# A change to a kernel

A Trainium2 kernel in raw Bass. Each change is traced through the code before it is run; then its result is given, and at the end why.

## The inputs

From the reference program:

~~~python
D_MODEL = 1024
BATCH = 1
SEQ = 512
DEPTH = 2
PLE_DIM = 256
HEAD_DIM = 64
N_Q_HEADS = 16
N_KV_HEADS = 4
Q_PER_KV = N_Q_HEADS // N_KV_HEADS
WINDOW = 128
BLOCK = 128
ROPE_THETA = 10000.0
ATT_Q = N_Q_HEADS * HEAD_DIM
ATT_KV = N_KV_HEADS * HEAD_DIM
RW_HEADS = 16
RW_HEAD = 64
RW_DIM = RW_HEADS * RW_HEAD
DECAY_RANK = 64
ICLR_RANK = 64
GATE_RANK = 160
RW_SHIFT_COLS = 3 * RW_DIM + DECAY_RANK + ICLR_RANK + GATE_RANK
D_IN = ATT_Q + 2 * ATT_KV + RW_SHIFT_COLS + 2 * D_MODEL
FFN_DIM = 2816
CONV_W = 3
NORM_EPS = 1e-6
GN_EPS = 64e-5
GRID_W = 64
CTX_LEN = 256
N_MIXERS = 3
Q_BLOCK = 128
ROPE_BASE = 10000.0
DIFF_DH = 64
DIFF_HEADS = D_MODEL // (2 * DIFF_DH)
GQA_DH = 128
GQA_HEADS = D_MODEL // GQA_DH
GQA_KV_HEADS = max(GQA_HEADS // 4, 1)
GQA_GROUP = GQA_HEADS // GQA_KV_HEADS
GLA_HEADS = 4
GLA_DK = D_MODEL // 2
GLA_DV = D_MODEL
GLA_DK_H = GLA_DK // GLA_HEADS
GLA_DV_H = GLA_DV // GLA_HEADS
GLA_GATE_RANK = 16
GLA_TAU = 16.0
GLA_CHUNK = 64
def setup_inputs(seed=0):
    out = dict(first_inputs(seed))
    for name, value in second_inputs(seed + 1).items():
        if name != "x":
            out[name + "_2"] = value
    return out
def setup_inputs(seed=0):
    import zlib
    import numpy as np
    out = dict(_drawn_inputs(seed))
    spreads = {}
    factors = {'att_sinks': 4.557,
     'rw_gn_b': 5.147,
     'conv_b': 4.876,
     'ctx_2': 3.694,
     'ada_b_2': 8.0,
     'norm1_g_2': 8.0,
     'norm2_g_2': 8.0,
     'diff_q_norm_2': 8.0,
     'diff_k_norm_2': 8.0,
     'diff_lambda_q1_2': 64.0,
     'diff_lambda_k1_2': 64.0,
     'diff_lambda_q2_2': 8.0,
     'diff_lambda_k2_2': 8.0,
     'diff_subln_2': 8.0,
     'gqa_q_norm_2': 8.0,
     'gqa_k_norm_2': 8.0}
    for name, (base, spread) in spreads.items():
        noise = np.random.default_rng([zlib.crc32(name.encode()), seed]).standard_normal(out[name].shape)
        drawn = base * np.exp(spread * noise) if base else spread * noise
        out[name] = jnp.asarray(drawn.astype(out[name].dtype))
    for name, factor in factors.items():
        out[name] = (out[name] * factor).astype(out[name].dtype)
    return out
~~~

## The kernel

This version passes the check below. Parts that the changes do not touch are left out, as marked.

~~~python
from contextlib import ExitStack
import numpy as np
import concourse.bass as bass
import concourse.mybir as mybir
F32 = mybir.dt.float32
F32R = mybir.dt.float32r
I32 = mybir.dt.int32
ALU = mybir.AluOpType
ACT = mybir.ActivationFunctionType
AX_X = mybir.AxisListType.X
ET = mybir.EngineType
P = 128
D = 1024
DT = D // P
S = 512
# ... lines 16 to 20 left out
FT = FFN // P
NQH, NKVH, HD = 16, 4, 64
CH = 64
NCH = S // CH
# ... lines 25 to 29 left out
PIECE = 8
SLOTS = 4
N_HYB = 64 + 16 + 16 + 128 + 24 + 192 + 8 + 16 + 128 + 64 + 16 * FT + 8 * FT + 80
TURN = PIECE * SLOTS
# ... lines 34 to 53 left out
CONST = {}
_at = 0
for _n, _w in (("ident", 128), ("ones_d", 128), ("ones_128", 128), ("blk", 128), ("blk_64", 128),
# ... lines 57 to 59 left out
    CONST[_n] = _at
    _at += _w
NCONST = _at
# ... lines 63 to 65 left out
class Counter:
    def __init__(self, k, name):
        self.k, self.name = k, name
        self.sem = k.nc.alloc_semaphore(name)
        self.const = 0
        k.counters.append(self)
    def now(self):
        return (self, self.const, tuple((lp, self.k.per.get((lp.name, self.name), 0)) for lp in self.k.loops))
class Engine:
    def __init__(self, k, eng, name, chain=True):
        self.k, self.eng, self.name, self.chain = k, eng, name, chain
        self.done = Counter(k, f"{name}_done")
        self.tick = k.nc.alloc_semaphore(f"{name}_tick")
        self.seen = {}
    def wait(self, *marks):
        regs, consts = [], []
        for m in marks:
            if m is None:
                continue
            if isinstance(m, list):
                for x in m:
                    self.wait(x)
                continue
            c, const, coefs = m
            open_ = []
            for lp, per in coefs:
                if lp.open:
                    if per:
                        open_.append((lp, per))
                else:
                    const += per * (lp.n - 1)
            if const <= 0 and not open_:
                continue
            key = (c.name, tuple(lp.name for lp, _ in open_))
            if self.seen.get(key, -1) >= const:
                continue
            self.seen[key] = const
            (regs if open_ else consts).append((c, const, open_))
        for c, const, open_ in regs:
            v = const
            for lp, per in open_:
                v = lp.var * per + v
            self.eng.wait_ge(c.sem, v)
            self.eng.sem_inc(self.tick, 1)
        for c, const, _ in consts:
            self.eng.wait_ge(c.sem, const)
    def do(self, fn, *args, w=(), **kw):
        if self.chain:
            self.wait(self.done.now())
        self.wait(*w) if isinstance(w, (list, tuple)) and not (len(w) == 3 and isinstance(w[0], Counter)) else self.wait(w)
        self.done.const += 1
        fn(*args, **kw).then_inc(self.done.sem, 1)
        return self.done.now()
    def dma(self, counter, dst, src, w=()):
        self.wait(*w) if isinstance(w, (list, tuple)) and not (len(w) == 3 and isinstance(w[0], Counter)) else self.wait(w)
        self.eng.dma_start(dst, src).then_inc(counter.sem, 16)
        counter.const += 16
        return counter.now()
class Kit:
# ... lines 125 to 133 left out
    def fence(self):
        marks = [e.done.now() for e in self.engines]
        for e in self.engines:
            e.wait(*[m for m in marks if m[0] is not e.done or e.chain])
    def note(self, name, mark):
        self.counted[("note", name)] = (mark[0].name, mark[1] - self.start[mark[0].name])
    def before(self, name):
# ... lines 141 to 147 left out
        now = c.now()
        return (c, const, now[2])
    def loop(self, name, n, body, fenced=True):
        start = {c.name: c.const for c in self.counters}
        self.start = start
        with self.nc.Fori(0, n, engines=(ET.PE, ET.Activation, ET.DVE, ET.Pool)) as i:
            lp = Loop(name, n, i)
            self.loops.append(lp)
            for e in self.engines:
                e.seen = {}
            if fenced:
                self.fence()
            body(i)
        self.loops.pop()
        lp.open = False
        for c in self.counters:
            one = c.const - start.get(c.name, 0)
            self.counted[(name, c.name)] = one
            c.const = start.get(c.name, 0) + one * n
        for e in self.engines:
            e.seen = {}
        self.fence()
def program(nc, a, per, probe=None):
    k = Kit(nc, per)
    pe, act, dve, pool = k.pe, k.act, k.dve, k.pool
    V, A, G, T = nc.vector, nc.scalar, nc.gpsimd, nc.tensor
    ring = nc.alloc_sbuf_tensor("ring", [P, TURN, P], F32)
    big = nc.alloc_sbuf_tensor("big", [P, 44160], F32)
    con = nc.alloc_sbuf_tensor("con", [P, NCONST], F32)
    tab = nc.alloc_sbuf_tensor("tab", [P, 2, S], F32)
    par = nc.alloc_sbuf_tensor("par", [P, max(NC1, NC2)], F32)
    sml = nc.alloc_sbuf_tensor("sml", [P, 640], F32)
# ... lines 180 to 185 stand in the diff
        v = big[:, at:at + n]
        if len(shape) == 2:
            return v.rearrange("p (a b) -> p a b", b=shape[1])
        if len(shape) == 3:
            return v.rearrange("p (a b c) -> p a b c", b=shape[1], c=shape[2])
        return v
    rounded = {}
    def region_r(at, n, width):
        assert at + n * width <= 44160
        out = []
        for o in range(at, at + n * width, width):
            if (o, width) not in rounded:
                rounded[o, width] = nc.alloc_sbuf_tensor_at(f"rounded{o}_{width}", [P, width], F32R,
                                                            offset=nc.lookup_mloc(big).addr + 4 * o)
            out.append(rounded[o, width][:])
        return out
    X = region(0, DT, T2)
    def c_(name, w=None):
        return con[:, CONST[name]:CONST[name] + (w or 128)]
    def p1(name, j=0, w=1):
        return par[:, COLS1[name] + j:COLS1[name] + j + w]
    def p2(name, j=0, w=1):
        return par[:, COLS2[name] + j:COLS2[name] + j + w]
    full = [Counter(k, f"w_full{s}") for s in range(SLOTS)]
    freed = Counter(k, "w_freed")
# ... lines 211 to 214 left out
    with nc.sync.Fori(1, n_pieces // SLOTS) as turn:
        for s in range(SLOTS):
            nc.sync.wait_ge(freed.sem, turn * SLOTS + (s - SLOTS + 2))
            nc.sync.sem_inc(sp_tick, 1)
            nc.sync.dma_start(ring[:, s * PIECE:(s + 1) * PIECE, :],
                              a["w"][bass.ds(turn * SLOTS + s, 1)].rearrange("a p t c -> p (a t) c")
# ... lines 221 to 223 left out
    def w_tiles(n=1):
        at = Stream.pos % TURN
        first = at % PIECE == 0
        assert at // PIECE == (at + n - 1) // PIECE
        if first:
            full[at // PIECE].const += 16
            pe.wait(full[at // PIECE].now())
        Stream.pos += n
        return ring[:, at:at + n, :].rearrange("p a b -> p (a b)"), first
    def mm(out, lhsT, rhs, start, stop, first=False, w=()):
        pe.wait(*w)
        i = T.matmul(out, lhsT, rhs, start=start, stop=stop, skip_group_check=True)
        if first:
            i.then_inc(freed.sem, 1)
            freed.const += 1
    def mm_last(out, lhsT, rhs, start, stop, w=()):
        return pe.do(T.matmul, out, lhsT, rhs, start=start, stop=stop, skip_group_check=True, w=w)
    class Banks:
        def __init__(self, ids):
            self.ids, self.i = ids, 0
            self.read = {b: [] for b in ids}
# ... lines 245 to 248 left out
    def spend(pos_pad):
        for _ in range(pos_pad):
            w, first = w_tiles()
            if first:
                mm(ps[:, 7, 0:2], w, c_("ident")[:, 0:2], True, True, first=True)
    def linear(n_out, kt, rhs, segs, evac, banks, ready):
        pe.wait(*ready)
        for n in range(n_out):
            bs = [banks.take() for _ in segs]
            pe.wait(*[banks.read[b] for b in bs])
            for q in range(kt):
                w, first = w_tiles()
                for si, (c0, cw) in enumerate(segs):
                    args = (ps[:, bs[si], 0:cw], w, rhs(q, c0, cw), q == 0, q == kt - 1)
                    if q == kt - 1 and si == len(segs) - 1:
                        assert not (first and si == 0)
                        mark = mm_last(*args)
                    else:
                        mm(*args, first=first and si == 0)
            r = evac(n, bs, mark)
            for b in bs:
                banks.read[b] = r
    class Cut:
        def __init__(self, at):
            n = PIECE * P
            *self.hi, lo0, lo1 = region_r(at, 4, n)
# ... lines 275 to 277 left out
        def cut(self, piece):
# ... lines 279 to 281 left out
            h = act.do(A.copy, self.hi[i], raw, w=[full[slot].now(), *self.free[i]])
            lo = dve.do(V.tensor_tensor, self.lo[i], raw, self.hi[i].bitcast(F32), ALU.subtract,
                        w=[full[slot].now(), h, *self.free[i]])
            self.ready[i] = [lo]
            self.ahead = piece + 1
        def tiles(self, n, more):
            at = Stream.pos % PIECE
            piece = Stream.pos // PIECE
            i = piece % 2
            first = at == 0
            if first:
                if self.ahead is None or self.ahead <= piece:
# ... lines 294 to 297 left out
            assert at + n <= PIECE
            Stream.pos += n
            sl = slice(at * P, (at + n) * P)
            return self.hi[i][:, sl], self.lo[i][:, sl], first, (i if at + n == PIECE else None)
        def used(self, i, mark):
            if i is not None:
                self.free[i] = [mark]
    def linear3(n_out, kt, act_hi, act_lo, segs, evac, banks, cut, ready, more_after):
        for n in range(n_out):
            bs = [banks.take() for _ in segs]
            pe.wait(*[banks.read[b] for b in bs])
            for q in range(kt):
# ... lines 310 to 316 left out
                for m_, (si, w, x) in enumerate(todo):
                    c0, cw = segs[si]
                    left[si] -= 1
                    args = (ps[:, bs[si], 0:cw], w, x(q, c0, cw), q == 0 and left[si] == 2,
                            q == kt - 1 and left[si] == 0)
                    if m_ == len(todo) - 1 and (q == kt - 1 or whole is not None):
                        mark = mm_last(*args)
                        cut.used(whole, mark)
                    else:
                        mm(*args, first=first and m_ == 0)
            r = evac(n, bs, mark)
            for b in bs:
                banks.read[b] = r
# ... lines 330 to 332 left out
    def halves(n, raw, hi, lo, w=(), lo_engine=None):
        marks = []
        for j in range(n):
            h = act.do(A.copy, hi(j), raw(j), w=w)
            marks.append(dve.do(V.tensor_tensor, lo(j), raw(j), hi(j).bitcast(F32), ALU.subtract, w=[h, *w]))
        return marks
    def sum_sq(src, n, segs, ones, bank_of, sq, ready=()):
        marks = [None, None]
        for j in range(n):
            t = act.do(A.activation, sq(j % 2), src(j), ACT.Square, w=[marks[j % 2], *ready])
            for si, (c0, cw) in enumerate(segs):
                pe.wait(t)
                args = (ps[:, bank_of[si], 0:cw], ones, sq(j % 2)[:, c0:c0 + cw], j == 0, j == n - 1)
                if si == len(segs) - 1:
                    marks[j % 2] = mm_last(*args)
                else:
                    mm(*args)
        return marks[(n - 1) % 2]
    def rsqrt(dst, src, eps, w=()):
        t = dve.do(V.tensor_scalar, dst, src, eps, None, ALU.add, w=w)
        t = act.do(A.activation, dst, dst, ACT.Sqrt, w=t)
        return dve.do(V.reciprocal, dst, dst, w=t)
    SEG1 = [(0, S)]
    SEG2 = [(0, S), (S, CTX)]
    load_c = Counter(k, "load_const")
    load_x = Counter(k, "load_x")
    load_p = Counter(k, "load_par")
# ... lines 360 to 365 stand in the diff
    act.dma(load_c, tab[:].bitcast(I32)[:, 0, :], a["pos"])
    act.dma(load_x, X[:, :, 0:S], a["x"])
    act.dma(load_x, X[:, :, S:T2], a["ctx"])
    for e in k.engines:
        e.wait(load_c.now(), load_x.now())
    def dump(name, ap):
        if probe and name in probe:
            k.fence()
            act.dma(dump_d, a["d_" + name], ap)
            act.wait(dump_d.now())
            act.do(A.copy, sml[:, 639:640], sml[:, 638:639])
            k.fence()
    dve.do(V.memset, sml[:, 600:640], 0.0)
    TMP0 = 10240
    ang, nn, r_ = region(TMP0, 1, S)[:, 0, :], region(TMP0 + S, 1, S)[:, 0, :], region(TMP0 + 2 * S, 1, S)[:, 0, :]
    TWO_PI = 6.283185307179586
    C1 = 6.28125
    C2 = float(np.float32(TWO_PI - C1).view(np.int32) >> 12 << 12)
    C2 = float(np.array(int(np.float32(TWO_PI - C1).view(np.int32)) >> 12 << 12, np.int32).view(np.float32))
    C3 = TWO_PI - C1 - C2
    MAGIC = 12582912.0
    dve.do(V.tensor_copy, ang, tab[:].bitcast(I32)[:, 0, :])
    dve.do(V.tensor_scalar, ang, ang, con[:, CONST["invf"]:CONST["invf"] + 1], None, ALU.mult)
    for which, shift in ((1, 0.0), (0, 0.25)):
        dve.do(V.tensor_scalar, nn, ang, 1.0 / TWO_PI, shift, ALU.mult, ALU.add)
        dve.do(V.tensor_scalar, nn, nn, MAGIC, MAGIC, ALU.add, ALU.subtract)
        dve.do(V.scalar_tensor_tensor, r_, nn, -C1, ang, ALU.mult, ALU.add)
        dve.do(V.scalar_tensor_tensor, r_, nn, -C2, r_, ALU.mult, ALU.add)
        dve.do(V.scalar_tensor_tensor, r_, nn, -C3, r_, ALU.mult, ALU.add)
        dve.do(V.tensor_scalar, r_, r_, shift * TWO_PI, None, ALU.add)
# ... lines 396 to 400 left out
    def norm_to(dst, segs, gain, bank_of, tmp_at, shift=None):
        lo, wd = 0, sum(c for _, c in segs)
        sq = lambda i: region(tmp_at + i * wd, 1, wd)[:, 0, :]
        rs = region(tmp_at + 2 * wd, 1, wd)[:, 0, :]
        t = sum_sq(lambda j: X[:, j, 0:wd], DT, segs, c_("ones_d"), bank_of, sq)
        for si, (c0, cw) in enumerate(segs):
            rsqrt(rs[:, c0:c0 + cw], ps[:, bank_of[si], 0:cw], EPS, w=t)
        for j in range(DT):
            for si, (c0, cw) in enumerate(segs):
                dve.do(V.scalar_tensor_tensor, dst[:, j, c0:c0 + cw], X[:, j, c0:c0 + cw], gain(j, si),
                       rs[:, c0:c0 + cw], ALU.mult, ALU.mult)
                if shift is not None:
                    dve.do(V.tensor_scalar, dst[:, j, c0:c0 + cw], dst[:, j, c0:c0 + cw], shift(j, si), None, ALU.add)
    def add_normed(Z, gain, bank, tmp_at, ready=()):
        sq = lambda i: region(tmp_at + i * S, 1, S)[:, 0, :]
        rs = sq(2)
        t = sum_sq(lambda j: Z[:, j, :], DT, SEG1, c_("ones_d"), [bank], sq, ready)
        rsqrt(rs, ps[:, bank, :], EPS, w=t)
        for j in range(DT):
            t = dve.do(V.scalar_tensor_tensor, Z[:, j, :], Z[:, j, :], gain(j), rs, ALU.mult, ALU.mult)
            t = pool.do(G.tensor_tensor, X[:, j, 0:S], X[:, j, 0:S], Z[:, j, :], ALU.add, w=t)
        return t
    def ffn_out(A_, Z, segs, banks):
        last = []
        def evac(n, bs, mark):
            r = []
            for si, (c0, cw) in enumerate(segs):
                r.append(act.do(A.copy, Z[:, n, c0:c0 + cw], ps[:, bs[si], 0:cw], w=mark))
# ... lines 429 to 433 left out
    H = region(6144, DT, S)
    TMP = A1 + 20480
    def hybrid(layer):
        act.dma(load_p, par[:, 0:NC1], a["par1"][bass.ds(layer, 1)].rearrange("a p c -> p (a c)"))
        for e in k.engines:
            e.wait(load_p.now())
        norm_to(H, SEG1, lambda j, si: p1("pre", j), [7], TMP)
        dump("h", H)
        k.fence()
        act.dma(st_x, x_spill.ap(), X[:, :, 0:S])
        hr = lambda q, c0, cw: H[:, q, c0:c0 + cw]
        Q, O, KK, VT = (region(A1, DT, S), region(A1 + 4096, DT, S), region(A1 + 8192, 2, S),
# ... lines 446 to 449 left out
        raw = [region(TMP + i * S, 1, S)[:, 0, :] for i in range(2)]
        t1 = [region(TMP + (2 + i) * S, 1, S)[:, 0, :] for i in range(2)]
        t2 = [region(TMP + (4 + i) * S, 1, S)[:, 0, :] for i in range(2)]
        done = {"raw": [[], []], "t1": [[], []]}
        def rope_to(dst):
            def evac(n, bs, mark):
                i = n % 2
                r = act.do(A.copy, raw[i], ps[:, bs[0], :], w=[mark, *done["raw"][i]])
                m = mm_last(ps[:, 4 + i, :], c_("rot_nx"), raw[i], True, True, w=[r, *rot_read[4 + i]])
                c = pool.do(G.tensor_tensor, t1[i], raw[i], COS, ALU.mult, w=[r, *done["t1"][i]])
                s = dve.do(V.tensor_tensor, t2[i], ps[:, 4 + i, :], SIN, ALU.mult, w=m)
                rot_read[4 + i] = [s]
                f = dve.do(V.tensor_tensor, dst[:, n, :], t1[i], t2[i], ALU.add, w=c)
                done["t1"][i] = [f]
                done["raw"][i] = [c, m]
                return [r]
            return evac
        linear(DT, DT, hr, SEG1, rope_to(Q), banks, [dve.done.now()])
        linear(2, DT, hr, SEG1, rope_to(KK), banks, ())
        pe.wait(*[banks.read[b] for b in banks.ids])
        for q in range(DT):
            w, first = w_tiles(2)
            for tt in range(4):
                args = (ps[:, tt, 0:256], H[:, q, tt * P:(tt + 1) * P], w, q == 0, q == DT - 1)
                if q == DT - 1:
                    m = mm_last(*args)
                else:
                    mm(*args, first=first and tt == 0)
        t = act.do(A.copy, VT, ps[:, 0:4, 0:256], w=m)
        dump("q", Q)
        k.fence()
        sc_read, pt_read = [], []
        Pb = [region(TMP + 1024 * (1 + i), 4, 256) for i in range(2)]
        PT = [region(TMP + 1024 * (3 + i), 4, 256) for i in range(2)]
# ... lines 484 to 501 left out
        for g in range(4):
            src = KK[64 * (g % 2):64 * (g % 2) + 64, g // 2, :]
# ... lines 504 to 544 left out
        def turn(it):
# ... lines 546 to 566 left out
        def weighted_values(it):
# ... lines 568 to 570 left out
            bank = 6 + i
            pe.wait(*pt_read, *o_read[bank])
            for hh in range(4):
                half = hh % 2
                for b in range(kw // P):
                    vt = VT[:, (n if n == 0 else n - 1) + b, g * 64:(g + 1) * 64]
                    o = ps[64 * half:64 * half + 64, bank, (hh // 2) * P:(hh // 2 + 1) * P]
                    args = (o, vt, PT[i][:, 2 * (hh % 2) + hh // 2, b * P:(b + 1) * P], b == 0, b == kw // P - 1)
# ... lines 579 to 583 left out
            o_read[bank] = [act.do(A.copy, O[:, 2 * g:2 * g + 2, n * P:(n + 1) * P],
                                   ps[:, bank, 0:256].rearrange("p (a c) -> p a c", c=P), w=m)]
        sc_mark = {0: scores(*steps[0])}
        s_used = [[], []]
        for it in range(len(steps) + 1):
# ... lines 589 to 592 left out
            if it > 0:
                turn(it - 1)
# ... lines 595 to 599 left out
        k.fence()
        gt = [region(TMP + i * S, 1, S)[:, 0, :] for i in range(2)]
        def gated(src, dst, extra=None):
            banks = Banks([0, 1, 2, 3])
            used = [[], []]
            for n in range(DT):
                i = n % 2
                def ev_gate(_, bs, mark):
                    return [act.do(A.activation, gt[i], ps[:, bs[0], :], ACT.Sigmoid, w=[mark, *used[i]])]
                def ev_y(_, bs, mark):
                    r = dve.do(V.tensor_tensor, dst[:, n, :] if extra is None else gt[i], ps[:, bs[0], :], gt[i],
                               ALU.mult, w=[mark, act.done.now()])
                    used[i] = [r]
                    if extra is not None:
                        used[i] = [dve.do(V.tensor_tensor, dst[:, n, :], gt[i], extra[:, n, :], ALU.add)]
                    return [r]
                linear(1, DT, hr, SEG1, ev_gate, banks, ())
                linear(1, DT, lambda q, c0, cw: src[:, q, c0:c0 + cw], SEG1, ev_y, banks, ())
        gated(O, M)
        dump("m", M)
        k.fence()
        act.dma(st_m, m_spill.ap(), M)
        LOW = region(A1 + 32256, 3, S)
        RKV = region(A1, 3 * DT, S)
        zb = [region(TMP + i * 520, 1, 520)[:, 0, :] for i in range(2)]
        dd = [region(TMP + 1040 + i * S, 1, S)[:, 0, :] for i in range(2)]
# ... lines 626 to 628 left out
        def shifted(dst, mu):
            used = [[], []]
            def evac(n, bs, mark):
                i = n % 2
                r = act.do(A.copy, zb[i][:, 1:S + 1], ps[:, bs[0], :], w=[mark, *used[i]])
                d = pool.do(G.tensor_tensor, dd[i], zb[i][:, 0:S], zb[i][:, 1:S + 1], ALU.subtract, w=[r, *used[i]])
                u = dve.do(V.scalar_tensor_tensor, dst(n), dd[i], mu(n), zb[i][:, 1:S + 1],
                           ALU.mult, ALU.add, w=d)
# ... lines 637 to 642 left out
        for e in k.engines:
            e.wait(st_m.now(), st_x.now())
        def rkv(i):
            b = Banks([0, 1, 2, 3])
            linear(DT, DT, hr, SEG1,
                   shifted(lambda n: RKV[:, bass.ds(i * DT + n, 1), :].rearrange("p a c -> p (a c)"),
                           lambda n: par[:, bass.ds(i * DT + (COLS1["mu_rkv"] + n), 1)]), b, ())
        k.loop("rkv", 3, rkv)
# ... lines 651 to 654 left out
        R, K, Vv = region(A1, DT, S), region(A1 + 4096, DT, S), region(A1 + 8192, DT, S)
        AT, BB = region(A1 + 12288, DT, S), region(A1 + 16384, DT, S)
        BON = X
        f = [region(TMP + i * S, 1, S)[:, 0, :] for i in range(20)]
        PC = sml[:, 32:32 + DT * NCH].rearrange("p (c j) -> p c j", j=DT)
        ka1 = sml[:, 24:32]
        t = dve.do(V.tensor_scalar, ka1, p1("k_a", 0, 8), -1.0, 1.0, ALU.mult, ALU.add)
        act.wait(t)
        prev = [[], []]
        for j in range(DT):
            o = 10 * (j % 2)
            sg, ia, Lc, eP, eN, eM, kk0, sq, rn, t3 = f[o:o + 10]
            bw, ba, bs_ = (0, 1, 2) if j % 2 == 0 else (3, 4, 5)
# ... lines 668 to 670 left out
            mm(ps[:, bw, :], w[0:64, :], LOW[0:64, 0, :], True, True, first=first)
            m = mm_last(ps[:, ba, :], w[64:128, :], LOW[64:128, 0, :], True, True)
            t = act.do(A.activation, sg, ps[:, bw, :], ACT.Sigmoid, bias=p1("w0", j), w=[m, *pw])
            ti = act.do(A.activation, ia, ps[:, ba, :], ACT.Sigmoid, bias=p1("a0", j), w=m)
            dve.do(V.tensor_scalar, sg, sg, -DECAY_C, None, ALU.mult, w=t)
            tl = dve.do(V.tensor_tensor_scan, Lc, con[:, CONST["segs"]:CONST["segs"] + S], sg, 0.0, ALU.mult, ALU.add)
            td = pool.do(G.tensor_tensor, eM, Lc, sg, ALU.subtract, w=tl)
# ... lines 678 to 680 left out
            tk = dve.do(V.tensor_scalar, kk0, K[:, j, :], p1("k_k", j), None, ALU.mult)
            tq = act.do(A.activation, sq, kk0, ACT.Square, w=tk)
            m = mm_last(ps[:, bs_, :], c_("blk"), sq, True, True, w=tq)
            tn = dve.do(V.tensor_scalar, rn, ps[:, bs_, :], 1e-24, None, ALU.max, w=m)
            tn = act.do(A.activation, rn, rn, ACT.Sqrt, w=tn)
            dve.do(V.reciprocal, rn, rn, w=tn)
            dve.do(V.tensor_tensor, kk0, kk0, rn, ALU.mult)
            dve.do(V.scalar_tensor_tensor, AT[:, j, :], kk0, -1.0, eM, ALU.mult, ALU.mult, w=te)
            dve.do(V.tensor_tensor, kk0, kk0, ia, ALU.mult, w=ti)
            dve.do(V.tensor_tensor, BB[:, j, :], kk0, eN, ALU.mult)
            dve.do(V.tensor_scalar, t3, ia, p1("k_a", j), ka1[:, j:j + 1], ALU.mult, ALU.add)
            dve.do(V.tensor_tensor, K[:, j, :], K[:, j, :], t3, ALU.mult)
            tb = dve.do(V.scalar_tensor_tensor, t3, R[:, j, :], p1("r_k", j), K[:, j, :], ALU.mult, ALU.mult)
            m = mm_last(ps[:, bs_, :], c_("blk"), t3, True, True, w=tb)
            dve.do(V.tensor_tensor, BON[:, j, 0:S], ps[:, bs_, :], Vv[:, j, :], ALU.mult, w=m)
            dve.do(V.tensor_tensor, K[:, j, :], K[:, j, :], eN, ALU.mult)
            t = dve.do(V.tensor_tensor, R[:, j, :], R[:, j, :], eP, ALU.mult)
            t2_ = dve.do(V.tensor_copy, PC[:, :, j], eP.rearrange("p (c s) -> p c s", s=CH)[:, :, CH - 1])
            prev[j % 2] = [t, t2_, m]
        dump("at", AT)
        dump("bb", BB)
        dump("kb", K)
# ... lines 703 to 820 stand in the diff
            o = 5 * (j % 2)
            sq, var, gg, c5, _ = f[o:o + 5]
            b0 = 3 * (j % 2)
            pe.wait(*prev[j % 2])
            m = mm_last(ps[:, b0, :], c_("blk_64"), Y[:, j, :], True, True)
            t = dve.do(V.tensor_tensor, Y[:, j, :], Y[:, j, :], ps[:, b0, :], ALU.subtract, w=m)
            t = act.do(A.activation, sq, Y[:, j, :], ACT.Square, w=[t, *prev[j % 2]])
            m = mm_last(ps[:, b0 + 1, :], c_("blk_64"), sq, True, True, w=t)
            w, first = w_tiles()
            w2_, first2 = w_tiles()
            mm(ps[:, b0 + 2, :], w, LOW[:, 1, :], True, False, first=first)
            mg = mm_last(ps[:, b0 + 2, :], w2_[0:32, :], LOW[0:32, 2, :], False, True)
            rsqrt(var, ps[:, b0 + 1, :], GN_EPS, w=m)
            dve.do(V.tensor_tensor, Y[:, j, :], Y[:, j, :], var, ALU.mult)
            dve.do(V.tensor_scalar, Y[:, j, :], Y[:, j, :], p1("gn_w", j), p1("gn_b", j), ALU.mult, ALU.add)
            dve.do(V.tensor_tensor, Y[:, j, :], Y[:, j, :], BON[:, j, 0:S], ALU.add)
            t = dve.do(V.tensor_tensor, Y[:, j, :], Y[:, j, :], ps[:, b0 + 2, :], ALU.mult, w=mg)
            prev[j % 2] = [t, act.done.now()]
        dump("yg", Y)
        k.fence()
        MA = region(A1 + 4096, DT, S)
# ... lines 842 to 847 stand in the diff
        banks = Banks([0, 1, 2, 3])
        m_hi, m_lo = region_r(A1, DT, S), region_r(A1 + 12288, DT, S)
        lo_marks = halves(DT, lambda j: MIX[:, j, :], lambda j: m_hi[j], lambda j: m_lo[j])
        def ev_z(n, bs, mark):
            return [act.do(A.copy, Z[:, n, :], ps[:, bs[0], :], w=mark)]
        cut_up_to(64)
        linear3(DT, DT, lambda q, c0, cw: m_hi[q][:, c0:c0 + cw], lambda q, c0, cw: m_lo[q][:, c0:c0 + cw], SEG1,
                ev_z, banks, Cut(A1 + 29824), lambda q: lo_marks[q], False)
        pool.wait(ld_x.now())
        dve.wait(ld_x.now())
        add_normed(Z, lambda j: p1("post", j), 7, TMP)
        k.fence()
        dump("x1", X[:, :, 0:S])
        norm_to(H, SEG1, lambda j, si: p1("fpre", j), [7], TMP)
        k.fence()
        AC = region(A1, FT, S)
        ZF = region(A1 + FT * S, DT, S)
        TF = A1 + (FT + DT) * S
        ub = [region(TF + i * 520, 1, 520)[:, 0, :] for i in range(4)]
        cv = [region(TF + 2080 + i * S, 1, S)[:, 0, :] for i in range(4)]
        h_hi, h_lo = region_r(A1 + 19488, DT, S), region_r(6144, DT, S)
        for u in ub:
            dve.do(V.memset, u[:, 0:2], 0.0)
        spend_to_turn()
        halves(DT, lambda j: H[:, j, :], lambda j: h_hi[j], lambda j: h_lo[j])
        cut = Cut(A1 + 29824)
        cut.cut(Stream.pos // PIECE)
        k.fence()
        def ffn_pair(i):
            banks = Banks([0, 1, 2, 3])
            for s_ in range(4):
                banks.read[s_] = [k.before(f"u{s_}")]
# ... lines 880 to 883 left out
            for pr in range(2):
                q = i * 2 + pr
                def evac(h, bs, mark):
                    s_ = 2 * pr + h
                    u = ub[s_]
                    r = act.do(A.copy, u[:, 2:S + 2], ps[:, bs[0], :], w=[mark, k.before(f"conv{s_}")])
                    k.note(f"u{s_}", r)
                    at = q if h == 0 else q + FT
                    def col(base, step=0):
                        return par[:, bass.ds(at + (COLS1[base] + step), 1)]
                    dve.do(V.tensor_scalar, cv[s_], u[:, 2:S + 2], col("cw", 88), col("cb"), ALU.mult, ALU.add,
                           w=[r, k.before(f"mul{pr}")])
                    dve.do(V.scalar_tensor_tensor, cv[s_], u[:, 1:S + 1], col("cw", 44), cv[s_], ALU.mult, ALU.add)
                    c = dve.do(V.scalar_tensor_tensor, cv[s_], u[:, 0:S], col("cw", 0), cv[s_], ALU.mult, ALU.add)
# ... lines 898 to 900 left out
                    else:
                        g = pool.do(G.tensor_tensor, AC[:, bass.ds(q, 1), :].rearrange("p a c -> p (a c)"), cv[s_],
# ... lines 903 to 911 left out
        k.loop("ffn1", FT // 2, ffn_pair, fenced=False)
# ... lines 913 to 916 left out
        def ev_zf(n, bs, mark):
            return [act.do(A.copy, ZF[:, n, :], ps[:, bs[0], :], w=mark)]
# ... lines 919 to 921 left out
        k.fence()
        dump("zf", ZF)
        add_normed(ZF, lambda j: p1("fpost", j), 7, TF)
        k.fence()
        dump("x2", X[:, :, 0:S])
        PT_ = region(A1, 2, S)
        E = region(A1 + 1024, DT, S)
        act.dma(load_e, PT_, a["p"][bass.ds(layer, 1)].rearrange("a p t c -> p (a t) c"))
        for e in (act, dve):
            e.wait(load_e.now())
# ... lines 932 to 934 left out
        xm = halves(DT, lambda j: X[:, j, 0:S], lambda j: x_hi[j], lambda j: x_lo[j])
# ... lines 936 to 938 left out
        for n in range(DT):
            i = n % 2
            kept = {}
            def ev_e(_, bs, mark):
# ... lines 943 to 946 left out
            def ev_g(_, bs, mark):
# ... lines 948 to 950 left out
                banks.read[kept["b"]] = [r]
# ... lines 952 to 954 left out
        k.fence()
        add_normed(E, lambda j: p1("ple", j), 7, TF)
        spend_to_turn()
        k.fence()
        dump("x3", X[:, :, 0:S])
# ... lines 960 to 964 left out
    k.loop("layers", L, hybrid_loop)
# ... lines 966 to 974 left out
    for e in k.engines:
        e.wait(load_p.now())
    act.do(A.activation, cond, p2("cond", 0, 16), ACT.Silu)
    condv = cond.rearrange("p (q c) -> p q c", c=2)
    def modulation(layer):
# ... lines 980 to 990 left out
        for n in range(12):
            pe.wait(*bank_read[n % 2])
            for q in range(DT):
                w, first = w_tiles(4)
                args = (ps[0:2, n % 2, :], condv[:, q, :], w, q == 0, q == DT - 1)
# ... lines 996 to 1024 left out
    def values_token_major(width, cols):
# ... lines 1026 to 1029 left out
        for half in range(n_rows):
            for q in range(DT):
                hi, lo, first, whole = cut.tiles(width, (Stream.pos // PIECE + 1) * PIECE < cut_end[0])
                for tt in range(6):
# ... lines 1034 to 1037 left out
                    args = (o, h2_lo[q][:, toks], hi, False, q == DT - 1)
# ... lines 1039 to 1103 left out
    def swiglu(segs):
# ... lines 1105 to 1128 left out
        part = [region_r(6144, DT, T2), region_r(A2 + FT * T2, FT - DT, T2)]
# ... lines 1130 to 1134 left out
    def attention_steps(steps, parts, scale, combine, values, out):
        n_parts = len(parts(steps[0]))
        E = [[region(TB2 + (2 * i + q) * T2, 1, T2)[:, 0, :] for q in range(2)] for i in range(2)]
# ... lines 1138 to 1142 left out
        def tail_transposes(s_):
# ... lines 1144 to 1146 left out
            for b in range(nb):
                o = ps[:, 4 + b // 4, (b % 4) * P:(b % 4 + 1) * P]
                src = E[i][0][:, b * P:(b + 1) * P]
# ... lines 1150 to 1162 left out
        def tail_values(s_, copied):
# ... lines 1164 to 1166 left out
            for b in range(nb):
                args = (ps[:, 6 + i, 0:P], values(steps[s_], 6 - nb + b), PTr[i][:, b, :], b == 0, b == nb - 1)
# ... lines 1169 to 1174 left out
        for s_ in range(len(steps) + 1):
            if s_ < len(steps):
                i = s_ % 2
                todo = []
                for q, (qs, ks, s0) in enumerate(parts(steps[s_])):
                    bank = 2 * (unit % 2)
                    pe.wait(*exp_read[unit % 2])
                    for c0, cw, b in key_segments(s0, T2):
                        at = 0 if s0 else b
# ... lines 1184 to 1216 left out
    dve.wait(load_c.now())
# ... lines 1218 to 1273 left out
    dve.wait(load_c.now())
# ... lines 1275 to 1301 left out
    act.wait(out_d.now())
# ... lines 1303 to 1310 left out
def _inter(*ws):
    cols = [w.reshape(w.shape[0] // P, P, w.shape[1] // P, P).transpose(2, 0, 1, 3) for w in ws]
    return np.concatenate(cols, axis=1).reshape(-1, P, P)
# ... lines 1314 to 1317 left out
def _constants():
    con = np.zeros((P, NCONST), np.float32)
    def put(name, m):
        con[:, CONST[name]:CONST[name] + m.shape[1]] = m
    eye = np.eye(P, dtype=np.float32)
# ... lines 1323 to 1455 left out
def kernel(**inputs):
# ... lines 1457 to 1461 left out
    _, counted = _build(arrays, {}, new_bass)
# ... lines 1463 to 1467 left out
~~~

## The check

Each version is built for the chip and then run in the instruction-level simulator with its race detector on. The run must end, and the outputs must be finite and agree with the reference within bounds. A version can fail by a data race, a semaphore race, a deadlock, NaN or inf, wrong values, a read of memory that it has not written, or a refusal by the build. The simulator fills memory that was never written with NaN and refuses most reads of bytes that still belong to an earlier tile.

## Change 1, to the kernel above

~~~diff
--- before.py
+++ after.py
@@ -180,6 +180,7 @@
     ps = nc.alloc_psum_tensor("ps", [P, 8, 512], F32)
     x_spill = nc.dram_tensor("x_spill", [P, DT, S], F32)
     m_spill = nc.dram_tensor("m_spill", [P, DT, S], F32)
+    h_spill = nc.dram_tensor("h_spill", [P, DT, S], F32)
     def region(at, *shape):
         n = int(np.prod(shape))
         assert at + n <= 44160, (at, shape)
@@ -360,6 +361,7 @@
     load_e = Counter(k, "load_ple")
     st_x, ld_x = Counter(k, "store_x"), Counter(k, "reload_x")
     st_m, ld_m = Counter(k, "store_m"), Counter(k, "reload_m")
+    st_h, ld_h = Counter(k, "store_h"), Counter(k, "reload_h")
     out_d = Counter(k, "store_out")
     dump_d = Counter(k, "dump")
     act.dma(load_c, con[:], a["con"])
@@ -703,118 +705,168 @@
         dump("rt", R)
         dump("bon", BON[:, :, 0:S])
         k.fence()
-        HS = 512
-        def chunk_buf(n, *shape):
-            return region(TMP + n * HS, *shape)
-        cAR = chunk_buf(0, DT, 2, CH)
-        cB, cK, cV = (chunk_buf(2 + i, DT, CH) for i in range(3))
-        XA, YA, XB, YB = (chunk_buf(5 + i, DT, CH) for i in range(4))
-        PA, PB, QA, QB = (chunk_buf(9 + i, DT, CH) for i in range(4))
-        OT, ARB, AAK, ARK = (chunk_buf(13 + i, DT, CH) for i in range(4))
-        tB, tK, tV = (chunk_buf(17 + i, DT, CH) for i in range(3))
-        RR, UU, ST = (chunk_buf(20 + i, DT, CH) for i in range(3))
-        dve.do(V.memset, ST, 0.0)
-        k.fence()
-        def heads(bank, terms, w, width=CH, wide=1):
-            pe.wait(*w)
-            for j in range(DT):
+        act.dma(st_h, h_spill.ap(), H)
+        for e in (act, dve, pool):
+            e.wait(st_h.now())
+        GP = DT // 2
+        NB = 14
+        rooms = [6144 + n * GP * P for n in range(8)] + [TMP + n * GP * P for n in range(2 * NB - 8)]
+        for at in rooms:
+            t = dve.do(V.memset, region(at, 1, GP * P), 0.0)
+        NAMES = ("AR", "cA", "cR", "B", "K", "V", "X", "Y", "Pw", "OT", "ARB", "AAK", "ARK", "ST")
+        mats = [{n: region(rooms[NB * g + x], GP, P) for x, n in enumerate(NAMES)} for g in range(2)]
+        k.fence()
+        def block(m, u):
+            return m[64 * u:64 * u + 64, :, 64 * u:64 * u + 64]
+        def scan_group(g, turn, n_chunks):
+            m_ = mats[g]
+            AR, cA, cR, MB, MK, MV, MX, MY, PW, OT, ARB, AAK, ARK, ST = (m_[n] for n in NAMES)
+            mine = slice(GP * g, GP * g + GP)
+            read = {b: [] for b in range(4 * g, 4 * g + 4)}
+            ident = c_("ident")
+            ident_b = ident.unsqueeze(1).to_broadcast([P, GP, P])
+            n_taken = [0]
+            def product(*terms, w=()):
+                b = 4 * g + n_taken[0] % 4
+                n_taken[0] += 1
+                pe.wait(*read[b], *w)
+                for j in range(GP):
+                    for n, (lt, rh) in enumerate(terms):
+                        args = (ps[:, b, j * P:(j + 1) * P], lt[:, j, :], rh[:, j, :], n == 0, n == len(terms) - 1)
+                        if j == GP - 1 and n == len(terms) - 1:
+                            m = mm_last(*args)
+                        else:
+                            mm(*args)
+                return b, m
+            def transposed(src, w=()):
+                b = 4 * g + n_taken[0] % 4
+                n_taken[0] += 1
+                pe.wait(*read[b], *w)
+                for j in range(GP):
+                    o = ps[:, b, j * P:(j + 1) * P]
+                    if j == GP - 1:
+                        m = pe.do(T.transpose, o, src[:, j, :], ident)
+                    else:
+                        T.transpose(o, src[:, j, :], ident)
+                return b, m
+            def out_of(b):
+                return ps[:, b, :].rearrange("p (j c) -> p j c", c=P)
+            def keep_act(dst, bm, w=()):
+                b, m = bm
+                read[b] = [act.do(A.copy, dst, out_of(b), w=[m, *w])]
+                return read[b][0]
+            def keep_dve(dst, bm, plus=None, w=()):
+                b, m = bm
+                if plus is None:
+                    read[b] = [dve.do(V.tensor_copy, dst, out_of(b), w=[m, *w])]
+                else:
+                    read[b] = [dve.do(V.tensor_tensor, dst, out_of(b), plus, ALU.add, w=[m, *w])]
+                return read[b][0]
+            def masked(dst, bm, part, mask):
+                b, m = bm
                 for u in range(2):
                     rows = slice(64 * u, 64 * u + 64)
-                    col = j * width
-                    o = ps[rows, bank + col // 512, col % 512:col % 512 + width]
-                    for n, (lt, rh) in enumerate(terms):
-                        lhs = lt[rows, j] if lt is not None else None
-                        r = rh[rows, j] if len(rh.shape) > 2 else rh[rows]
-                        if len(r.shape) == 3:
-                            r = r.rearrange("p a c -> p (a c)")
-                        if len(lhs.shape) == 3:
-                            lhs = lhs.rearrange("p a c -> p (a c)")
-                        args = (o, lhs, r, n == 0, n == len(terms) - 1)
-                        if j == DT - 1 and u == 1 and n == len(terms) - 1:
-                            return mm_last(*args)
-                        mm(*args)
-        def bank_v(b):
-            return ps[:, b, :].rearrange("p (j c) -> p j c", c=CH)
-        def masked(dst, bank2, part, mask, w):
-            src = ps[:, bank2:bank2 + 2, :].rearrange("p b (j x c) -> p (b j) x c", x=2, c=CH)[:, :, part, :]
-            return dve.do(V.tensor_tensor, dst, src, mask.unsqueeze(1).to_broadcast([P, DT, CH]), ALU.mult, w=w)
-        def cm(name):
-            return con[:, CONST[name]:CONST[name] + CH]
-        def scan_chunk(c):
-            cols = bass.ds(c * CH, CH)
-            ta = pool.do(G.tensor_copy, cAR[:, :, 0, :], AT[:, :, cols])
-            tr = act.do(A.copy, cAR[:, :, 1, :], R[:, :, cols])
-            tb = dve.do(V.tensor_copy, cB, BB[:, :, cols])
-            tk = act.do(A.copy, cK, K[:, :, cols])
-            tv = pool.do(G.tensor_copy, cV, Vv[:, :, cols])
-            cA = cAR[:, :, 0, :]
-            cR = cAR[:, :, 1, :]
-            m = heads(0, [(cB, cAR)], [ta, tr, tb], width=128)
-            m2 = heads(4, [(cA, cB)], [])
-            m1 = heads(2, [(cK, cAR)], [tk], width=128)
-            eye = cm("eye64")
-            m3 = heads(5, [(cB, eye)], [])
-            heads(6, [(cK, eye)], [])
-            m4 = heads(7, [(cV, eye)], [tv])
-            yb = masked(YA, 0, 0, cm("m_diagT"), [m])
-            xb = dve.do(V.tensor_tensor, XA, bank_v(4), cm("m_diag").unsqueeze(1).to_broadcast([P, DT, CH]),
-                        ALU.mult, w=m2)
-            eyeb = eye.unsqueeze(1).to_broadcast([P, DT, CH])
-            g1 = pool.do(G.tensor_tensor, PA, XA, eyeb, ALU.add, w=xb)
-            g2 = pool.do(G.tensor_tensor, QA, YA, eyeb, ALU.add, w=yb)
-            masked(OT, 0, 0, cm("m_offT"), [])
-            b0 = masked(ARB, 0, 1, cm("m_incT"), [])
-            masked(AAK, 2, 0, cm("m_strT"), [m1])
-            b2 = masked(ARK, 2, 1, cm("m_incT"), [])
-            act.do(A.copy, tB, bank_v(5), w=m3)
-            act.do(A.copy, tK, bank_v(6), w=m4)
-            b5 = act.do(A.copy, tV, bank_v(7))
-            q0 = heads(0, [(YA, XA)], [xb, yb, b0, b2])
-            q1 = heads(1, [(XA, YA)], [])
-            e0 = dve.do(V.tensor_copy, XB, bank_v(0), w=q0)
-            e1 = act.do(A.copy, YB, bank_v(1), w=q1)
-            q0 = heads(2, [(YB, XB)], [e0, e1])
-            q1 = heads(3, [(XB, YB)], [])
-            q2 = heads(4, [(YB, PA)], [g1])
-            q3 = heads(5, [(XB, QA)], [g2, b5])
-            e0 = act.do(A.copy, XA, bank_v(2), w=[q0, g1])
-            e1 = act.do(A.copy, YA, bank_v(3), w=[q1, g2])
-            e2 = dve.do(V.tensor_tensor, PB, bank_v(4), PA, ALU.add, w=q2)
-            e3 = dve.do(V.tensor_tensor, QB, bank_v(5), QA, ALU.add, w=q3)
-            q0 = heads(0, [(YA, XA)], [e0, e1])
-            q1 = heads(1, [(XA, YA)], [])
-            q2 = heads(6, [(YA, PB)], [e2])
-            q3 = heads(7, [(XA, QB)], [e3])
-            e0 = act.do(A.copy, XB, bank_v(0), w=q0)
-            e1 = act.do(A.copy, YB, bank_v(1), w=q1)
-            e2 = dve.do(V.tensor_tensor, PA, bank_v(6), PB, ALU.add, w=q2)
-            e3 = dve.do(V.tensor_tensor, QA, bank_v(7), QB, ALU.add, w=q3)
-            q2 = heads(4, [(YB, PA)], [e0, e1, e2])
-            q3 = heads(5, [(XB, QA)], [e3])
-            e2 = dve.do(V.tensor_tensor, PB, bank_v(4), PA, ALU.add, w=q2)
-            e3 = dve.do(V.tensor_tensor, QB, bank_v(5), QA, ALU.add, w=q3)
-            q0 = heads(2, [(OT, PB)], [e2])
-            q1 = heads(3, [(PB, OT)], [])
-            e0 = act.do(A.copy, XA, bank_v(2), w=q0)
-            e1 = dve.do(V.tensor_copy, YA, bank_v(3), w=q1)
-            q0 = heads(0, [(YA, XA)], [e0, e1])
-            e0 = act.do(A.copy, XB, bank_v(0), w=q0)
-            q0 = heads(1, [(XB, QB)], [e0, e3])
-            e0 = dve.do(V.tensor_tensor, YB, bank_v(1), QB, ALU.add, w=q0)
-            q0 = heads(4, [(XA, YB)], [e0])
-            e4 = dve.do(V.tensor_tensor, QA, bank_v(4), YB, ALU.add, w=q0)
-            q1 = heads(5, [(cA, ST), (AAK, tV)], [dve.done.now()])
-            e5 = act.do(A.copy, RR, bank_v(5), w=q1)
-            q2 = heads(6, [(QA, RR)], [e4, e5])
-            e6 = act.do(A.copy, UU, bank_v(6), w=q2)
-            q3 = heads(7, [(tB, UU), (tK, tV)], [e6])
-            q4 = heads(2, [(ST, cR), (UU, ARB), (tV, ARK)], [])
-            e7 = dve.do(V.tensor_tensor, ST, bank_v(7), ST, ALU.add, w=[q3, q4])
-            pc = sml[:, bass.ds(c * DT + 32, DT)].unsqueeze(2).to_broadcast([P, DT, CH])
-            dve.do(V.tensor_tensor, ST, ST, pc, ALU.mult)
-            act.do(A.copy, R[:, :, cols], bank_v(2), w=q4)
-        k.loop("chunks", NCH, scan_chunk)
+                    src = ps[rows, b, :].rearrange("p (j x c) -> p j x c", x=2, c=CH)[:, :, part, :]
+                    mk = con[rows, CONST[mask]:CONST[mask] + CH].unsqueeze(1).to_broadcast([64, GP, CH])
+                    t = dve.do(V.tensor_tensor, block(dst, u), src, mk, ALU.mult, w=m)
+                read[b] = [t]
+                return t
+            end = None
+            for sub in range(n_chunks):
+                cols = bass.ds(turn * (n_chunks * CH) + sub * CH, CH)
+                AR4 = AR.rearrange("p j (x c) -> p j x c", c=CH)
+                t_ar = pool.do(G.tensor_copy, AR4[:, :, 0, :], AT[:, mine, cols], w=end)
+                t_ar2 = act.do(A.copy, AR4[:, :, 1, :], R[:, mine, cols], w=end)
+                def blocks_in(e, f, dst, src):
+                    for u in range(2):
+                        t = e.do(f, block(dst, u), src[64 * u:64 * u + 64, mine, cols], w=end)
+                    return t
+                t_b = blocks_in(dve, V.tensor_copy, MB, BB)
+                t_k = blocks_in(act, A.copy, MK, K)
+                t_a = blocks_in(pool, G.tensor_copy, cA, AT)
+                t_r = blocks_in(act, A.copy, cR, R)
+                t_v = blocks_in(pool, G.tensor_copy, MV, Vv)
+                yield
+                ba = product((MB, AR), w=[t_ar, t_ar2, t_b])
+                ka = product((MK, AR), w=[t_k])
+                t_y = masked(MY, ba, 0, "m_diagT")
+                yield
+                tb = transposed(MB)
+                tx = transposed(MY, w=[t_y])
+                masked(OT, ba, 0, "m_offT")
+                t_arb = masked(ARB, ba, 1, "m_incT")
+                t_x = keep_act(MX, tx)
+                t_p = pool.do(G.tensor_tensor, PW, MX, ident_b, ALU.add, w=t_x)
+                yield
+                x2 = product((MY, MX), w=[t_x])
+                y2 = product((MX, MY))
+                masked(AAK, ka, 0, "m_strT")
+                t_ark = masked(ARK, ka, 1, "m_incT")
+                t_x = keep_act(MX, x2, w=[y2[1], t_p])
+                t_y = keep_dve(MY, y2)
+                t_tb = keep_act(MB, tb)
+                yield
+                y4 = product((MX, MY), w=[t_x, t_y])
+                x4 = product((MY, MX))
+                p2 = product((MY, PW), w=[t_p])
+                t_y = keep_dve(MY, y4, w=[p2[1]])
+                t_x = keep_act(MX, x4)
+                t_p = keep_dve(PW, p2, PW, w=[t_p])
+                tk = transposed(MK)
+                t_tk = keep_act(MK, tk)
+                yield
+                y8 = product((MX, MY), w=[t_x, t_y])
+                p3 = product((MY, PW), w=[t_p])
+                t_y = keep_act(MY, y8, w=[p3[1]])
+                t_p = keep_dve(PW, p3, PW)
+                tv = transposed(MV, w=[t_v])
+                t_tv = keep_act(MV, tv)
+                yield
+                p4 = product((MY, PW), w=[t_y, t_p])
+                t_p = keep_dve(PW, p4, PW)
+                rr = product((cA, ST), (AAK, MV), w=[t_a, t_ark, t_tv])
+                t_rr = keep_act(AR, rr)
+                yield
+                h = product((OT, PW), w=[t_p])
+                ht = product((PW, OT))
+                q = transposed(PW)
+                t_h = keep_act(MX, h)
+                t_ht = keep_dve(MY, ht)
+                t_q = keep_dve(PW, q)
+                yield
+                h2 = product((MY, MX), w=[t_h, t_ht])
+                w1 = product((MX, PW), w=[t_q])
+                t_h2 = keep_act(OT, h2)
+                t_q = keep_dve(PW, w1, PW)
+                yield
+                w2 = product((OT, PW), w=[t_h2, t_q])
+                t_q = keep_dve(PW, w2, PW)
+                yield
+                u_ = product((PW, AR), w=[t_q, t_rr])
+                t_u = keep_act(MX, u_)
+                yield
+                st = product((MB, MX), (MK, MV), w=[t_u, t_tb, t_tk])
+                yy = product((ST, cR), (MX, ARB), (MV, ARK), w=[t_r, t_arb, t_ark])
+                t_st = keep_dve(ST, st, ST, w=[yy[1]])
+                pc = sml[:, bass.ds(turn * (n_chunks * DT) + (sub * DT + 32 + GP * g), GP)]
+                t_st = dve.do(V.tensor_tensor, ST, ST, pc.unsqueeze(2).to_broadcast([P, GP, P]), ALU.mult)
+                for u in range(2):
+                    rows = slice(64 * u, 64 * u + 64)
+                    t = act.do(A.copy, R[rows, mine, cols],
+                               ps[rows, yy[0], :].rearrange("p (j c) -> p j c", c=P)[:, :, 64 * u:64 * u + 64],
+                               w=yy[1])
+                read[yy[0]] = [t]
+                pe.wait(t_st)
+                end = yy[1]
+                yield
+        PER_TURN = 2
+        def scan_turn(i):
+            groups = [scan_group(g, i, PER_TURN) for g in range(2)]
+            for _ in zip(*groups):
+                pass
+        k.loop("chunks", NCH // PER_TURN, scan_turn)
         dump("y", R)
+        act.dma(ld_h, H, h_spill.ap())
         Y = R
         prev = [[], []]
         for j in range(DT):
@@ -842,6 +894,7 @@
         act.dma(ld_m, MA, m_spill.ap())
         act.dma(ld_x, X[:, :, 0:S], x_spill.ap())
         dve.wait(ld_m.now())
+        pe.wait(ld_h.now())
         MIX, Z = region(A1 + 12288, DT, S), region(A1 + 8192, DT, S)
         gated(Y, MIX, MA)
         k.fence()
~~~

### Trace

1. The diff, hunk by hunk.
 - Adds DRAM tensor `h_spill`, `[P, DT, S]`.
 - Adds counters `st_h`, `ld_h`.
 - Replaces the scan. H is stored to `h_spill`; 28 rooms of `GP * P` = 512 columns are laid over H and TMP and zeroed. `scan_group` runs as two interleaved generators, group g on PSUM banks 4g..4g+3, taken in rotation by `n_taken`. The loop "chunks" goes from 8 trips to 4 trips of two chunks.
 - After the loop `act.dma(ld_h, H, h_spill.ap())`.
 - Before `gated(Y, MIX, MA)`, `pe.wait(ld_h.now())`.

2. Rooms. `GP` = 4 and `NB` = 14. Eight rooms from 6144 end at 6144 + 8·512 = 10240, exactly H. Twenty rooms from TMP end at TMP + 10240. The old chunk buffers took 23 rooms, to TMP + 11776 = A1 + 32256, where `LOW` starts. The new ones stop 1536 columns short of it. `rooms[NB*g + x]` tops out at index 27 of 28. No overlap.

3. Does the H spill get overwritten while the store still reads it? A `k.fence()` precedes the store, and act, dve and pool each wait `st_h.now()` (16 more per layer) before dve's memsets. A second fence follows them. PE writes only PSUM, so it needs no wait of its own. Closed by `e.wait(st_h.now())`.

4. Does the reload collide with readers of group 0's rooms? `k.loop` ends in `self.fence()`, so act waits for PE, dve and pool before issuing `ld_h`. The group norm uses TMP, `LOW`, Y and BON, and nothing printed there touches H. PE waits `ld_h` before `gated` reads `hr`. The later H rewrite by dve comes after a fence whose PE mark is past that wait. Closed.

5. Are unwritten bytes read? All 28 rooms are memset, so the off-diagonal blocks of MB, MK, MV, cA, cR, OT, ARB, AAK, ARK and ST start at 0. Full-width copies come from products of block-diagonal matrices or their transposes, which keep those zeros. AR is filled by two copies, A in columns 0..63 and R in 64..127 of each j. Closed.

6. Algebra. x2 = MYᵀMX = X², y2 = Y², p2 = X²P, y8 = Y⁸, p3 = X⁴P, p4 = X⁸P. Then h = OTᵀP, ht = PᵀOT, Q = Pᵀ, w1 = hᵀQ, w2 = (h²)ᵀ(Q + hᵀQ). The removed code applied the same commuting factors in the other order. The pc columns are 32 + (2·turn + sub)·8 + 4g, matching `PC`'s (c j) layout; the last is 32 + 56 + 4 = 92..95. Chunk columns for turn 3, sub 1 are 448..511. Consistent.

7. Operands. Pool's work (`AR4`, `cA`, `MV`, `PW`) is SBUF only, as the Trainium skill requires of GpSimd. `transposed` writes fp32 to PSUM. Each product is 4·128 fp32 = 2048 bytes, one bank. The `masked` slices start at partition 0 or 64 on input and output alike. The `None` value of `end` is skipped by `if m is None`.

8. PSUM rotation. A bank may be retaken only when `read[b]` already names its last reader, or when that reader is ordered before the new write in another way, such as another wait or a fence. Group 0, sub 0, in code order:
 - `ba` bank 0, `ka` bank 1, `tb` bank 2, `tx` bank 3, so n_taken = 4.
 - `masked(MY/OT/ARB, ba)` sets `read[0]`; `keep_act(MX, tx)` sets `read[3]`.
 - `x2` takes 4 % 4 = bank 0 and waits the ARB mask through `read[0]`. Good.
 - `y2 = product((MX, MY))` takes 5 % 4 = bank 1.
 
 Bank 1 still holds `ka`. Its two readers come later in the code: `masked(AAK, ka, 0, "m_strT")` and `t_ark = masked(ARK, ka, 1, "m_incT")`, both after the `y2` line.

9. Does any wait on `y2` cover those reads anyway? `product` does `pe.wait(*read[b], *w)`. For `y2`, w is empty and `read[1]` is the initial `[]`. PE order puts `y2` after `x2`, which waits `t_x` (act, from `tx`) and the ARB mask. On dve the AAK and ARK masks of group 0 follow the OT and ARB masks of both groups. So PE's waits reach only ARB of group 0, before the AAK read. In the other direction, the AAK and ARK masks wait only `m`, ka's own mark, plus dve's chain, so they do not wait for `y2` either. The two accesses are unordered both ways.

10. Does interleaving with group 1 supply an order? `zip` runs group 0's stage, then group 1's. Before `x2` of group 0, PE has issued group 1's `tb` and `tx`, the latter waiting on group 1's MY mask, still before group 0's AAK mask on dve. No link. Group 1 repeats the pattern with banks 4..7: `ka` on 5, `y2` on 5.

11. The other trips. The sequence takes 24 products and transposes per chunk: 4, 2, 4, 3, 2, 3, 2, 1, 1, 2 by stage. 24 % 4 = 0, so sub 1 again places `ka` and `y2` on bank 1. There `read[1]` names the copy of the previous chunk's `u_`, which precedes `ka`. Every chunk of every turn has the fault.

12. The remaining banks: y4 2 (`tb` kept before), x4 3, p2 0, tk 1 (y2 kept), y8 2, p3 3, tv 0, p4 1, rr 2, h 3, ht 0, q 1, h2 2, w1 3, w2 0, u_ 1, st 2, yy 3. Each one's predecessor was evacuated in code first. Only `ka` is retaken too early.

13. What it does: PE writes 2 KiB of bank 1 over partitions 0..127 while dve may be reading the same bytes for AAK and ARK. The Trainium skill on PSUM says a TensorE write with a VectorE read in one bank and quadrant at once is a collision, and that the hardware does not arbitrate. Depending on timing, AAK and ARK would hold masked Y² instead of KᵀA and KᵀR, so wrong values could follow as well.

14. Weighing. The spill, rooms, algebra and operand legality close. The missing order between `y2`'s write and `ka`'s two reads exists on every schedule and arises in the first chunk, before any output comparison. The race detector should report it ahead of any wrong values. The forecast is a data race on PSUM bank 1 (and 5).

Verdict before the run: it fails with a data race (chance of passing: 4 in 100).

### Result

The version failed with a data race.

~~~text
PsumBankConflict: PSUM bank conflict (core 0): DVE READ(ps) and the earlier PE WRITE(ps) both use PSUM bank 1, partitions 0-31, and nothing orders them: the earlier instruction is PE instruction #835 and engine DVE is only synchronized with PE instructions through #807.
Prior Instruction I-7180 :  PE Matmult out=[dt.float32@ps_set+896:[[4096, 128], [1, 128]]] in=[dt.float32@big_set+10112:[[44160, 128], [1, 128]], dt.float32@big_set+9600:[[44160, 128], [1, 128]]] start_tensor_calc=True stop_tensor_calc=True tile_size=(128, 128) tile_position=(0, 0)  update:S[pe_done]++1
Current Instruction I-7187 : DVE TensorTensor out=[dt.float32@big_set+32256:[[44160, 64], [128, 4], [1, 64]]] in=[dt.float32@ps_set+512:[[4096, 64], [128, 4], [1, 64]], dt.float32@con_set+1280:[[2177, 64], [0, 4], [1, 64]]] op=AluOpType.mult  update:S[dve_done]++1
~~~

## Trying a fix

Steps 8 and 9 already found this fault. The PE write #835 is `y2`'s last matmul, at ps column 896 in bank 1; the DVE read at ps column 512 is `masked(AAK, ka, 0, "m_strT")`. The `ka` masks must precede `y2`, so that its `read[b]` wait names them.

~~~diff
--- before.py
+++ after.py
@@ -799,8 +799,8 @@
                 t_p = pool.do(G.tensor_tensor, PW, MX, ident_b, ALU.add, w=t_x)
                 yield
+                masked(AAK, ka, 0, "m_strT")
+                t_ark = masked(ARK, ka, 1, "m_incT")
                 x2 = product((MY, MX), w=[t_x])
                 y2 = product((MX, MY))
-                masked(AAK, ka, 0, "m_strT")
-                t_ark = masked(ARK, ka, 1, "m_incT")
                 t_x = keep_act(MX, x2, w=[y2[1], t_p])
                 t_y = keep_dve(MY, y2)
~~~

With both masks earlier in the code, `read[b]` for `ka`'s bank names the ARK mask, and DVE's chain covers AAK. `y2` waits for it in both groups and both chunks. Every other bank is evacuated before it is retaken. The masks wait only for `ka`, already issued on PE, so no cycle arises, and no room or column count changes. The residual risk is a later fault or wrong values in code that the failing run never reached. Chance of passing: 87 in 100.

The patched version passed the check.

The run confirms that the patched version passes in the simulator, not run on a chip. The patch cures the fault: `y2` now waits for the last read of its bank, and no other instruction gains a wait of its own. PE works in order, so what it issues after `y2` also stands behind the `ka` masks. Groups and chunks share the moved lines, so no other place needs mending.

## Why change 1 failed

A rotated PSUM bank may be written again only after its last reader, and `product` waits only for readers already recorded in `read[b]` when it is traced, and for the marks in `w`, which `y2` leaves empty. The removed code named them outright: `q0 = heads(0, [(YA, XA)], [xb, yb, b0, b2])`, with `b2` the ARK mask. The Trainium skill on PSUM says a TensorE write and a VectorE read in one bank and quadrant at once raise `PSUM_COLLISION` and give wrong data.

The trace in hindsight. Steps 8 and 9 decided it, and they hold.

One slip, in step 11: "4, 2, 4, 3, 2, 3, 2, 1, 1, 2 by stage" is false for the first entry, since a `yield` follows `ka`. From the stage of `ba` on, the stages take 2, 2, 2, 4, 3, 2, 3, 2, 1, 1, 2. The total of 24 and the bank assignments stand.

The patched version's pass settles, for the simulator, the spill, reload, rooms and algebra of steps 2 to 7 and the other bank reuses of step 12. Group 1's like fault on bank 5 (step 10) follows from the same code but is not in the message; the same moved lines remove it.

To carry over. When PSUM banks rotate and the guard is a list of readers recorded as the code is traced, number every bank take in code order and check that each reader of a bank is recorded before the call that retakes it, or is ordered before that write by another wait or by the chain of its engine.
